# A change to a kernel

A Trainium2 kernel in Tile. Each change is traced through the code before it is run; then its result is given, and at the end why.

## The reference

~~~python
import jax, jax.numpy as jnp
from jax import lax
import numpy as np
D_MODEL = 1024
BATCH = 1
SEQ = 1024
DEPTH = 1
EPS = 1e-6
POOL_WINDOWS = (2, 4, 8, 16)
N_POOL_GROUPS = len(POOL_WINDOWS)
POOL_WIDTH = D_MODEL // 2
POOL_GC = POOL_WIDTH // N_POOL_GROUPS
HEAD_DIM = 64
N_Q_HEADS = (D_MODEL // 2) // HEAD_DIM
N_KV_HEADS = 2
GROUP = N_Q_HEADS // N_KV_HEADS
ATTN_WIDTH = N_Q_HEADS * HEAD_DIM
KV_WIDTH = N_KV_HEADS * HEAD_DIM
WINDOW = 128
BLOCK = 128
NEG_INF = -1e30
ROPE_THETA = 500000.0
ROT_DIM = HEAD_DIM // 4
N_BRANCHES = 2
GATE_WIDTH = N_BRANCHES * D_MODEL
IN_SPLITS = (POOL_WIDTH, POOL_WIDTH + ATTN_WIDTH, POOL_WIDTH + ATTN_WIDTH + KV_WIDTH,
             POOL_WIDTH + ATTN_WIDTH + 2 * KV_WIDTH)
IN_WIDTH = POOL_WIDTH + ATTN_WIDTH + 2 * KV_WIDTH + GATE_WIDTH
D_FF = 4 * D_MODEL
kernel_name = "hybrid_pool_swa_sink_gated_block"
def _rmsnorm(x, g):
    xf = x.astype(jnp.float32)
    r = lax.rsqrt(jnp.mean(xf * xf, axis=-1, keepdims=True) + EPS)
    return (xf * r * g.astype(jnp.float32)).astype(x.dtype)
def _partial_rotary(t, cos, sin):
    half = ROT_DIM // 2
    t1 = t[..., :half]
    t2 = t[..., half:ROT_DIM]
    c = cos[None, :, None, :].astype(t.dtype)
    s = sin[None, :, None, :].astype(t.dtype)
    return jnp.concatenate([t1 * c - t2 * s, t2 * c + t1 * s, t[..., ROT_DIM:]], axis=-1)
def _multiscale_pool(u, w_pool, pool_scale):
    B, S, _ = u.shape
    uf = u.astype(jnp.float32)
    cs = jnp.pad(jnp.cumsum(uf, axis=1), ((0, 0), (1, 0), (0, 0)))
    t = jnp.arange(S)
    pooled = []
    for gi, w in enumerate(POOL_WINDOWS):
        c = cs[..., gi * POOL_GC:(gi + 1) * POOL_GC]
        upper = c[:, 1:]
        lower = jnp.pad(c[:, :S + 1 - w], ((0, 0), (w - 1, 0), (0, 0)))
        count = jnp.minimum(t + 1, w).astype(jnp.float32)[None, :, None]
        pooled.append((upper - lower) / count)
    pooled = jnp.stack(pooled, axis=2)
    diff = (pooled - uf.reshape(B, S, N_POOL_GROUPS, POOL_GC)).astype(u.dtype)
    mixed = jnp.einsum('bsgc,gcd->bsgd', diff, w_pool)
    return mixed.reshape(B, S, POOL_WIDTH) * pool_scale
def _sliding_window_sink_attention(q, k, v, sinks):
    B, S = q.shape[0], q.shape[1]
    nb = S // BLOCK
    qb = q.reshape(B, nb, BLOCK, N_KV_HEADS, GROUP, HEAD_DIM)
    def with_prev(t):
        tb = t.reshape(B, nb, BLOCK, N_KV_HEADS, HEAD_DIM)
        prev = jnp.pad(tb[:, :-1], ((0, 0), (1, 0), (0, 0), (0, 0), (0, 0)))
        return jnp.concatenate([prev, tb], axis=2)
    kk = with_prev(k)
    vv = with_prev(v)
    scale = HEAD_DIM ** -0.5
    s = jnp.einsum('bnqhgd,bnkhd->bnhgqk', qb, kk).astype(jnp.float32) * scale
    qi = jnp.arange(BLOCK)[:, None]
    kj = jnp.arange(2 * BLOCK)[None, :]
    rel = qi + BLOCK - kj
    band = (rel >= 0) & (rel < WINDOW)
    has_prev = (jnp.arange(nb) > 0)[:, None, None] | (kj >= BLOCK)[None]
    valid = band[None] & has_prev
    s = jnp.where(valid[None, :, None, None], s, NEG_INF)
    sink = jnp.broadcast_to(sinks.astype(jnp.float32).reshape(1, 1, N_KV_HEADS, GROUP, 1, 1),
                            s.shape[:-1] + (1,))
    p = jax.nn.softmax(jnp.concatenate([s, sink], axis=-1), axis=-1)[..., :-1]
    o = jnp.einsum('bnhgqk,bnkhd->bnqhgd', p.astype(v.dtype), vv)
    return o.reshape(B, S, ATTN_WIDTH)
def setup_inputs(seed: int = 0) -> dict:
    key = jax.random.key(seed)
    ks = jax.random.split(key, 16)
    nrm = jax.random.normal
    f32 = jnp.float32
    def gain(k):
        return 1.0 + 0.1 * nrm(k, (DEPTH, D_MODEL), f32)
    return {
        "x": nrm(ks[0], (BATCH, SEQ, D_MODEL), f32),
        "g_mix_pre": gain(ks[1]),
        "w_in": nrm(ks[2], (DEPTH, D_MODEL, IN_WIDTH), f32) * D_MODEL ** -0.5,
        "b_in": 0.02 * nrm(ks[3], (DEPTH, IN_WIDTH), f32),
        "w_pool": nrm(ks[4], (DEPTH, N_POOL_GROUPS, POOL_GC, POOL_GC), f32) * POOL_GC ** -0.5,
        "pool_scale": 1.0 + 0.1 * nrm(ks[5], (DEPTH, POOL_WIDTH), f32),
        "attn_sinks": 0.5 * nrm(ks[6], (DEPTH, N_Q_HEADS), f32),
        "w_branch_pool": nrm(ks[7], (DEPTH, POOL_WIDTH, D_MODEL), f32) * POOL_WIDTH ** -0.5,
        "w_branch_attn": nrm(ks[8], (DEPTH, ATTN_WIDTH, D_MODEL), f32) * ATTN_WIDTH ** -0.5,
        "w_out": nrm(ks[9], (DEPTH, D_MODEL, D_MODEL), f32) * D_MODEL ** -0.5,
        "g_mix_post": gain(ks[10]),
        "g_mlp_pre": gain(ks[11]),
        "w_up": nrm(ks[12], (DEPTH, D_MODEL, D_FF), f32) * D_MODEL ** -0.5,
        "w_down": nrm(ks[13], (DEPTH, D_FF, D_MODEL), f32) * D_FF ** -0.5,
        "g_mlp_post": gain(ks[14]),
    }
def reference(x, g_mix_pre, w_in, b_in, w_pool, pool_scale, attn_sinks, w_branch_pool,
              w_branch_attn, w_out, g_mix_post, g_mlp_pre, w_up, w_down, g_mlp_post):
    B, S, _ = x.shape
    pos = jnp.arange(S, dtype=jnp.float32)
    inv_freq = ROPE_THETA ** (-jnp.arange(0, ROT_DIM, 2, dtype=jnp.float32) / ROT_DIM)
    ang = pos[:, None] * inv_freq[None, :]
    cos, sin = jnp.cos(ang), jnp.sin(ang)
    for l in range(DEPTH):
        h = _rmsnorm(x, g_mix_pre[l])
        proj = jnp.einsum('bsd,de->bse', h, w_in[l]) + b_in[l]
        u_pool, q, k, v, gates = jnp.split(proj, IN_SPLITS, axis=-1)
        y_pool = _multiscale_pool(u_pool, w_pool[l], pool_scale[l])
        q = _partial_rotary(q.reshape(B, S, N_Q_HEADS, HEAD_DIM), cos, sin)
        k = _partial_rotary(k.reshape(B, S, N_KV_HEADS, HEAD_DIM), cos, sin)
        v = v.reshape(B, S, N_KV_HEADS, HEAD_DIM)
        y_attn = _sliding_window_sink_attention(
            q.reshape(B, S, N_KV_HEADS, GROUP, HEAD_DIM), k, v, attn_sinks[l])
        g = jax.nn.sigmoid(gates.astype(jnp.float32)).astype(x.dtype)
        g_pool, g_attn = g[..., :D_MODEL], g[..., D_MODEL:]
        merged = (g_pool * jnp.einsum('bsc,cd->bsd', y_pool, w_branch_pool[l])
                  + g_attn * jnp.einsum('bsc,cd->bsd', y_attn, w_branch_attn[l]))
        mix = jnp.einsum('bsd,de->bse', merged, w_out[l])
        x = x + _rmsnorm(mix, g_mix_post[l])
        h2 = _rmsnorm(x, g_mlp_pre[l])
        ff = jnp.einsum('bsf,fd->bsd',
                        jnp.square(jax.nn.relu(jnp.einsum('bsd,df->bsf', h2, w_up[l]))), w_down[l])
        x = x + _rmsnorm(ff, g_mlp_post[l])
    return x
_drawn_inputs = setup_inputs
def setup_inputs(seed=0):
    import zlib
    import numpy as np
    out = dict(_drawn_inputs(seed))
    spreads = {}
    factors = {'b_in': 3.3, 'attn_sinks': 8.0}
    for name, (base, spread) in spreads.items():
        noise = np.random.default_rng([zlib.crc32(name.encode()), seed]).standard_normal(out[name].shape)
        drawn = base * np.exp(spread * noise) if base else spread * noise
        out[name] = __import__('jax').numpy.asarray(drawn.astype(out[name].dtype))
    for name, factor in factors.items():
        out[name] = (out[name] * factor).astype(out[name].dtype)
    return out
~~~

## The kernel

This version passes the check below. Parts that the changes do not touch are left out, as marked.

~~~python
import numpy as np
from contextlib import ExitStack, nullcontext
import concourse.bass as bass
import concourse.tile as tile
from concourse import mybir
from concourse._compat import with_exitstack
F32 = mybir.dt.float32
F32R = mybir.dt.float32r
AF = mybir.ActivationFunctionType
ALU = mybir.AluOpType
AX = mybir.AxisListType
P = 128
S = 1024
# ... lines 14 to 23 left out
F = 4096
NF = F // P
# ... lines 26 to 40 left out
def block_kernel(ctx: ExitStack, tc, xt, x, consts, vecs, sinks, b_qkv, g_post, g_mlp, g_mlp_post,
# ... lines 42 to 45 left out
    bcp = ctx.enter_context(tc.tile_pool(name="bcp", bufs=2))
# ... lines 47 to 53 left out
    def nm(s):
        cnt[0] += 1
        return f"{s}_{cnt[0]}"
    def stage(shape):
        return st.tile([P] + shape, F32, tag="st", name=nm("st"))
    def wslot(shape):
        return wp.tile([P] + shape, F32R, tag="wh", name=nm("wh"))
    yp_pool = tc.tile_pool(name="yy", bufs=4, side="right")
    yy = yp_pool.__enter__()
    ga_ = ctx.enter_context(tc.tile_pool(name="ga", bufs=6))
    ap_pool = tc.tile_pool(name="ap", bufs=1)
    ap_ = ap_pool.__enter__()
    def at(tag, bufs, shape, dt=F32):
        return ap_.tile([P] + shape, dt, tag=tag, name=nm(tag), bufs=bufs)
# ... lines 68 to 73 left out
    def f32(ap):
        return ap.bitcast(F32)
    def split(hi, lo, src, eng=dve, first=None):
        if first is None:
            act.copy(hi, src)
        else:
            first.tensor_copy(hi, src)
        return eng.tensor_tensor(lo, src, f32(hi), ALU.subtract)
# ... lines 82 to 138 left out
    xpool = tc.tile_pool(name="xp", bufs=16, side="right", reuse_waits="tile")
# ... lines 140 to 159 left out
    def scaled(t, xs, gk, th, a, b):
        src = xs[:, th * 512 + a:th * 512 + b]
        act.activation(t[:, 0, a:b], src, AF.Identity, scale=gk)
        dve.scalar_tensor_tensor(t[:, 1, a:b], src, gk, f32(t[:, 0, a:b]), ALU.mult, ALU.subtract)
    later = []
# ... lines 165 to 169 left out
    for k in range(NK):
# ... lines 171 to 191 left out
        if k % 2 == 0:
            wkv.append(ga_.tile([P, 2, 2, 256], F32R, tag="ga", name=nm("wkv")))
        kv = wkv[-1]
        first = k == 0
# ... lines 196 to 303 left out
    def score(n, g):
# ... lines 305 to 309 left out
        s4 = scores[n][:, :, 2 * g:2 * g + 2, :]
# ... lines 311 to 321 left out
    def score_prev(n, g):
        s4, other = prev.pop((n, g))
# ... lines 324 to 343 left out
    def attend_t(n):
        s8 = scores.pop(n)
        pt = [at("s4", 4, [NH, P], F32R) for _ in range(2)]
        bs = bank("sc", [2, 4, P])
# ... lines 348 to 403 left out
    class Pairs:
# ... lines 405 to 415 left out
        def operand(self, p, i):
            r0, r1_ = self.raw[2 * p], self.raw.get(2 * p + 1)
            if i in (5, 6, 3):
                if p not in self.sums:
                    self.sums[p] = ga_.tile([P, 2, 4, P], F32, tag="ga", name=nm("ws"))
                    dve.tensor_tensor(self.sums[p][:, 0], r1_[:, :4], r1_[:, 4:], ALU.add)
                src, s2 = self.sums[p][:, 0], self.sums[p][:, 1]
                if i == 6:
                    dve.tensor_tensor(s2, src, r0[:, :4], ALU.subtract)
                    src = s2
                elif i == 3:
                    src = r0[:, 4:]
                    dve.tensor_tensor(src, src, s2, ALU.subtract)
            elif i == 7:
                src = r0[:, :4]
                dve.tensor_tensor(src, r0[:, :4], r1_[:, :4], ALU.subtract)
            else:
                src = r0[:, :4] if i == 1 else r0[:, 4:] if i == 2 else r1_[:, 4:]
# ... lines 434 to 457 left out
        def mm(self, b, p, i, kts=range(4), after=False):
# ... lines 459 to 472 left out
        def start(self, p, b, src=None):
# ... lines 474 to 562 left out
    def wb_mm(gi):
        whi, wlo = wb[gi]
        t = ga_.tile([P, D], F32, tag="ga", name=nm("wt"))
        bs = [bank("mm") for _ in range(2)]
# ... lines 567 to 579 left out
    def others():
# ... lines 581 to 601 left out
        steps = [(p, i) for p in spilled + (6, 7) for i in (1, 2)]
# ... lines 603 to 631 left out
    def chain_steps(gis):
        for gi in gis:
            f, step = chains[gi]
# ... lines 635 to 656 left out
        w, (t, step) = WINDOWS[gi], chains.pop(gi)
# ... lines 658 to 703 left out
        for names, src in zip((("T1", "T3"), ("T4", "T2")), raw_x.pop(kt)):
# ... lines 705 to 822 left out
    gp_pool = tc.tile_pool(name="gp", bufs=17, reuse_waits="tile")
# ... lines 824 to 826 left out
    def gr(shape):
        return gp.tile([P] + shape, F32R, tag="g", name=nm("gr"))
# ... lines 829 to 844 left out
        gt.m1(6, bank("mm"), ga_.tile([P, S], F32, tag="ga", name=nm("f0")))
        gt.split37(8, wslot)
        gt.split56(8, wslot)
        gt.m1(7, bank("mm"), ga_.tile([P, S], F32, tag="ga", name=nm("f0")))
# ... lines 849 to 942 left out
        gt.mm(gt.chain[0], 0, 6, after=True)
# ... lines 944 to 949 left out
        gt.mm(gt.chain[0], 0, 7, after=True)
# ... lines 951 to 987 left out
                attn_hi("B11", (0, 0), yp_tile)
# ... lines 989 to 1032 left out
    def ba_mm(b, p, i, after=False):
# ... lines 1034 to 1044 left out
        ba_mm(b, p, 2, after=True)
# ... lines 1046 to 1061 left out
        ba_mm(b, p, 4, after=True)
# ... lines 1063 to 1065 left out
        ba_mm(b, p, 3, after=True)
        dve.tensor_tensor(f, f, b, ALU.add)
        dve.tensor_tensor(z[:, V], z[:, V], f, ALU.mult)
    with tc.manual_schedule(engines=MANUAL):
# ... lines 1070 to 1077 left out
        act.copy(f1[:, V], c)
        dve.tensor_tensor(f1[:, V], f1[:, V], e, ALU.add)
        gt.operand(7, 4)
        gt.mm(c, 6, 4, after=True)
        dve.tensor_tensor(u2, u2, b6, ALU.add)
        attn_block("B21", (0, 1), yp_tile)
        act.copy(f1[:, U], c)
        gt.mm(e, 6, 3, after=True)
# ... lines 1086 to 1093 left out
        attn_hi("T1", (0, 0), gr)
# ... lines 1095 to 1100 left out
        gt.mm(b7, 7, 4, after=True)
# ... lines 1102 to 1108 left out
        gt.mm(b5, 7, 3, after=True)
# ... lines 1110 to 1116 left out
        for p in range(4):
# ... lines 1118 to 1135 left out
            else:
                pool_split(POOLS[p - 1], gr if p == 3 else yp_tile)
            ba_m6(p)
            if p == 0:
                attn_block("T4", (0, 1), yp_tile)
                attn_block("B22", (1, 1), ar)
# ... lines 1142 to 1158 left out
    def parts(hi, lo):
        return hi, lo
    def flip(dst, src):
        act.activation(dst, src, AF.Identity, scale=-1.0)
    def split_half(tile_, src):
        t = tile_([2, 512])
        split(t[:, 0, :], t[:, 1, :], src)
        return t[:, 0, :], t[:, 1, :]
    def merged(m):
        zp = zm[m]
        first, second = zp[:, :512], zp[:, 512:]
        if m < 4:
            if m % 2 == 0:
                s3raw.append(ga_.tile([P, 2, 512], F32, tag="ga", name=nm("s3")))
            Am["A11"][m] = split_half(gr, first)
            dve.tensor_tensor(s3raw[m // 2][:, m % 2, :], first, second, ALU.subtract)
        else:
            k = m - 4
            s2, s1 = zm[k][:, :512], zm[k][:, 512:]
            Am["A12"][k] = split_half(ar, first)
            dve.tensor_tensor(s1, second, s1, ALU.subtract)
            dve.tensor_tensor(s2, s2, s1, ALU.add)
    def sum4(k):
        first = zm[4 + k][:, :512]
        dve.tensor_tensor(first, zm[k][:, :512], first, ALU.subtract)
    def wo_rows(c, h, j):
        return w_o[4 * h + 2 * c:4 * h + 2 * c + 2].rearrange("k p n -> p k n")[:, :, 512 * j:512 * j + 512]
    def wo_split(name, c, src, tile_):
        hi, lo = tile_(name + "h"), tile_(name + "l")
        split(hi, lo, flat(src))
# ... lines 1189 to 1191 left out
    def wo_raw(name, c, tile_):
        h, j = {"B11": (0, 0), "B12": (0, 1), "B21": (1, 0), "B22": (1, 1)}[name]
# ... lines 1194 to 1196 left out
    def wo_add(t, name, c):
        h, j = {"B11": (0, 0), "B12": (0, 1), "B21": (1, 0), "B22": (1, 1)}[name]
# ... lines 1199 to 1208 left out
    def bp_split(m):
        t = wslot([2, 4, P])
        w_of[m] = t[:, 0], t[:, 1]
        split(*w_of[m], wraw_of.pop(m))
    def bp_mul(m):
# ... lines 1214 to 1218 left out
        zm.append(zp)
    b11 = {}
    with tc.manual_schedule(engines=MANUAL):
# ... lines 1222 to 1225 left out
        for m in range(8):
# ... lines 1227 to 1242 left out
            if m == 1:
                q1 = [wo_raw("B11", c, wraw) for c in range(2)]
                for c in range(2):
                    wo_add(q1[c], "B12", c)
            if m in (4, 5):
                b11[m - 4] = wo_raw("B11", m - 4, stage)
            if m in (5, 6):
                wo_split("B11", m - 5, b11[m - 5], wo_early)
    xpool.__exit__(None, None, None)
    xqpool = tc.tile_pool(name="xq", bufs=4, side="right", reuse_waits="tile")
    xq = xqpool.__enter__()
    opool = tc.tile_pool(name="wo", bufs=12, side="right", reuse_waits="tile")
# ... lines 1255 to 1259 left out
    b21 = [wo_raw("B21", c, stage) for c in range(2)]
# ... lines 1261 to 1273 left out
    def wo_mm(bs, a, w, after=False):
        for t in range(4):
            for k in range(4):
                for j, (ah, wh) in enumerate(PASSES):
                    pe.matmul(bs[t], Am[a][k][ah][:, t * P:(t + 1) * P], Wm[w][k][wh],
                              start=not after and k == 0 and j == 0, stop=k == 3 and j == 2, skip_group_check=after)
            yield t
    osq = sp.tile([P, 2, NT], F32, tag="osq", name="osq", bufs=1)
    nsq = sp.tile([P, NT], F32, tag="nsq", name="nsq", bufs=1)
    orr = sp.tile([P, NT], F32, tag="orr", name="orr", bufs=1)
    ort = sp.tile([P, 7, NT], F32, tag="ort", name="ort", bufs=1)
# ... lines 1285 to 1315 left out
    def build_first(kt, h):
# ... lines 1317 to 1319 left out
        t = gr([2, 512])
# ... lines 1321 to 1324 left out
        X["B21" if h else "B11"][kt] = t
    def tr_second(kt):
        return tr_block(1, kt), tr_block(1, 4 + kt)
    def build_second(kt, b12, b22):
        tmp = ga_.tile([P, 2, 512], F32, tag="ga", name=nm("tt"))
# ... lines 1330 to 1339 left out
        X["B22"][kt] = t
        both_splits("T3", "T2", kt, tmp)
        dve.tensor_tensor(r21, r21, t2, ALU.subtract)
    def both_splits(n1, n2, kt, src):
        hi, lo = (yy.tile([P, 2, 512], F32R, tag="y", name=nm(n1)) if kt == 0 else
                  fp.tile([P, 2, 512], F32R, tag="T", name=nm(n1)) for _ in range(2))
        split(flat(hi), flat(lo), flat(src))
        for i, n in enumerate((n1, n2)):
# ... lines 1348 to 1353 left out
    def up_close0(m, f):
        act.activation(f[:, 512:], f[:, 512:], AF.Relu)
        act.activation(f, f, AF.Square)
        def store():
            g = f_odd.pop(m + 1)
            t = g32([2, 512])
            s2 = t[:, 1, :]
            s4 = (g32([S]) if m < 2 * NF0 else bcp.tile([P, S], F32, tag="bc", name=nm("s4")))[:, :512]
            dve.tensor_tensor(t[:, 0, :], f[:, 512:], g[:, 512:], ALU.add)
            dve.tensor_tensor(t[:, 1, :], t[:, 0, :], f[:, :512], ALU.subtract)
            dve.tensor_tensor(f[:, 512:], f[:, :512], f[:, 512:], ALU.subtract)
            dve.tensor_tensor(s4, g[:, :512], t[:, 1, :], ALU.subtract)
# ... lines 1366 to 1390 stand in the diff
    def up_close1(m, f):
        act.activation(f, f, AF.Relu)
        up_square(m, f)
# ... lines 1394 to 1401 stand in the diff
        up_square(m, f)
    def up_big(shape):
        return xq.tile([P] + shape, F32R, tag="x1", name=nm("wx"))
    up = Pairs(w_up, up_big, lambda: g32([S]), up_close_first, up_close0, up_close1, up_close_third)
    X = up.X
    with tc.manual_schedule(engines=MANUAL):
# ... lines 1408 to 1410 left out
        q3 = [wo_raw("B12", c, wraw) for c in range(2)]
        for c in range(2):
            wo_add(q3[c], "B22", c)
        for t in wo_mm(bm, "A11", "B11"):
            if t == 0:
                wo_split("B21", 0, b21[0], wo_tile)
            elif t == 1:
                wo_split("B21", 1, b21[1], wo_tile)
            else:
                wo_split("Q1", t - 2, q1[t - 2], wo_tile)
                wo_add(q1[t - 2], "B22", t - 2)
            ct[4 + t] = xq.tile([P, D], F32, tag="x1", name=nm("c2"))
            act.copy(ct[4 + t][:, :512], bm[t])
        flip(gpost_b[:, 512:], gpost_b[:, 512:])
        def s12(k):
            hi, lo = gr([D]), gr([D])
            split(hi, lo, zm[k])
            Am["S2"][k] = hi[:, :512], lo[:, :512]
            Am["S1"][k] = hi[:, 512:], lo[:, 512:]
        b22 = [wo_raw("B22", c, stage) for c in range(2)]
# ... lines 1431 to 1433 left out
        for t in wo_mm(bm, "A12", "B21", True):
            ct[t] = yy.tile([P, D], F32, tag="y", name=nm("c1"))
            act.copy(ct[t][:, :512], bm[t])
            sum4(t)
        for c in range(2):
            wo_split("B22", c, b22[c], wo_tile)
        ba = [bank("at") for _ in range(4)]
        for t in wo_mm(ba, "S1", "Q1"):
            act.copy(ct[4 + t][:, 512:], ba[t])
            Am["A22"][t] = split_half(ar, zm[4 + t][:, 512:])
            if t < 2:
                wo_split("Q2", t, q1[t], wo_tile)
                wo_add(q1[t], "B21", t)
            else:
                for k in (2 * t - 4, 2 * t - 3):
                    Am["S4"][k] = split_half(gr, zm[4 + k][:, :512])
# ... lines 1450 to 1453 left out
        for t in wo_mm(bm, "S2", "Q2"):
# ... lines 1455 to 1458 left out
            Am["S3"][t] = split_half(gr, s3raw[t // 2][:, t % 2, :])
# ... lines 1460 to 1463 left out
    with tc.manual_schedule(engines={mybir.EngineType.PE}):
        for n in range(4):
            load_res(n)
        for t in wo_mm(ba, "S4", "B22", True):
# ... lines 1468 to 1513 left out
                out_add(5)
    opool.__exit__(None, None, None)
    fpool = tc.tile_pool(name="fp", bufs=12, side="right", reuse_waits="tile")
# ... lines 1517 to 1523 stand in the diff
    f_rows = f_dram.rearrange("(s k) p c n -> s c p k n", k=2)
    early_raw, opers = {}, {}
    def f_block(c, s_):
        return f_rows[s_, c]
    def w_block(name, s_):
        h, dj = B_OF[name]
        return w_rows[s_, h][:, :, dj * 512:(dj + 1) * 512]
    def m1_late(p):
        up.m1(p, bank("mm"), bcp.tile([P, S], F32, tag="bc", name=nm("f0")) if p < 6 else None)
# ... lines 1533 to 1593 left out
    for p in range(1, NP):
        first = p < NF0
        last = p == NP - 1
        for i in (6, 5, 7, 4, 3) if first else (1, 6, 2, 7, 5, 4, 3) if last else (1, 6, 2, 5, 7, 4, 3):
            up.operand(p, i)
        if p == NP - 1:
            for s_, (ft, wt) in ((0, (stage([2, 512]), stage([2, 512]))), (1, (stage([2, 512]), g32([2, 512]))),
                                 (2, (g32([2, 512]), g32([2, 512])))):
                nc.sync.dma_start(ft, f_block(A_OF[1], s_))
                nc.sync.dma_start(wt, w_block("B11", s_))
                early_raw[s_] = ft, wt
            fo = wslot([2, 512]), wslot([2, 512])
            split(*fo, early_raw[0][0])
            wo_ = gr([2, 512]), gr([2, 512])
            split(*wo_, early_raw[0][1])
            opers[1, 0] = fo, wo_
        if p < NP - 1:
            load_pair(p + 1)
        if last:
            up.m1(p, bank("at"))
        elif first:
# ... lines 1615 to 1620 left out
        if last:
            b6 = bank("at")
            up.mm(b6, p, 6)
        elif not first:
# ... lines 1625 to 1628 left out
        if last:
# ... lines 1630 to 1632 left out
        if not first:
# ... lines 1634 to 1642 left out
    rpool = tc.tile_pool(name="rp", bufs=24, side="right", reuse_waits="tile")
    rp = rpool.__enter__()
    dl = ctx.enter_context(tc.tile_pool(name="dl", bufs=16, reuse_waits="tile"))
    def acc4(name):
        return [dl.tile([P, 512], F32, tag="acc", name=nm(name), bufs=8) for _ in range(4)]
    def raw_tile_of(shape):
        return dl.tile([P] + shape, F32, tag="raw", name=nm("raw"), bufs=4)
    def raw_tile():
        return raw_tile_of([2, 512])
    sq = sp.tile([P, 2, NT], F32, tag="fsq", name="fsq", bufs=1)
    rr = sp.tile([P, NT], F32, tag="frr", name="frr", bufs=1)
# ... lines 1654 to 1660 stand in the diff
        res[name, s_] = t
    behind = []
    def later(name, s_):
# ... lines 1664 to 1700 stand in the diff
    def halved(t):
        return t.rearrange("p k (a b) -> p (k a) b", b=256)
    def quarters(i, s_, ft, wt):
        fs, w = raw_tile_of([3, 256]), halved(wt)
        nc.sync.dma_start(fs, e_dram(i, s_))
        tt = res.pop(("T", s_))
        f2, w2 = [wslot([3, 256]) for _ in range(2)], [ar([4, 256]) for _ in range(2)]
        split(*f2, fs)
        split(*w2, tt)
        w1, f1 = [ar([4, 256]) for _ in range(2)], [wslot([4, 256]) for _ in range(2)]
        for k in (slice(2, 4), slice(0, 1)):
            split(w1[0][:, k, :], w1[1][:, k, :], w[:, k, :])
        split(*f1, halved(ft))
        opers[i, s_] = f1, f2, w1, w2
    PARTS = {1: (0, 0, 2, 0), 2: (0, 2, 2, 2), 3: (1, 2, 2, 3), 4: (0, 3, 3, 3), 5: (1, 0, 3, 0), 6: (1, 1, 3, 2),
             7: (0, 1, 3, 1)}
    ONTO = {2: (0, 0), 3: (0, 1), 4: (2, 0)}
    part = {}
    def block_of(t4, r, j):
# ... lines 1720 to 1751 stand in the diff
            for j, (fh, wh) in enumerate(PASSES):
                pe.matmul(bs[t], fo[fh][:, k2, t * P:(t + 1) * P], wo_[wh][:, k2, :],
                          start=not after and s2 == 0 and k2 == 0 and j == 0,
                          stop=(s2, k2) == last[:2] and j == 2, skip_group_check=after)
    def fin_sq(n, dj, v):
        squared.append(act.activation(junk, v, AF.Square, scale=ROOT_D, accum_out=sq[:, dj, n:n + 1]))
    def fin_gain(dj, o, v):
        dve.tensor_tensor(o, v, gfin_b[:, dj * 512:(dj + 1) * 512], ALU.mult)
    def fin_half(n, dj, v):
        fin_sq(n, dj, v)
        fin_gain(dj, v, v)
# ... lines 1763 to 1770 left out
    def square_x1(n):
        t = flat(raw_tile())
        nc.sync.dma_start(t, x1_dram[n])
        act.activation(t, t, AF.Square, scale=ROOT_D, accum_out=nsq[:, n:n + 1])
# ... lines 1775 to 1782 left out
    def fin_out(n, hv):
        if n not in xf:
            read_x1(n, stage([2, 512]))
        for dj in (1, 0):
            o = xf[n][:, dj, :]
            dve.scalar_tensor_tensor(o, hv[dj][n % 4], rr[:, n:n + 1], o, ALU.mult, ALU.add)
            (nc.scalar if dj and n == NT - 1 else nc.sync).dma_start(out[n][:, dj * 512:(dj + 1) * 512], o)
    def last_tile(i, n, b, order):
        t = n - 4
        sums = small(2, "sq")
        b2 = bank("at", [256])
        for h, o in ((0, b[:, :256]), (1, b2)):
            c = slice(h * 256, (h + 1) * 256)
            for s2, k2, _ in order:
                fo, wo_ = opers[i, s2]
                for j, (fh, wh) in enumerate(PASSES):
                    pe.matmul(o, fo[fh][:, k2, t * P:(t + 1) * P], wo_[wh][:, k2, c],
                              start=h == 1 and k2 == 0 and j == 0, stop=k2 == 1 and j == 2, skip_group_check=h == 0)
# ... lines 1801 to 1804 left out
            act.activation(junk[:, c], u[t][:, c], AF.Square, scale=ROOT_D, accum_out=sums[:, h:h + 1])
        e = small()[:, :1]
        dve.tensor_tensor(e, sq[:, 1, n:n + 1], sums[:, 0:1], ALU.add)
        s, ms, r, t2 = (small()[:, :1] for _ in range(4))
        act.activation(s, sums[:, 1:2], AF.Sqrt, bias=e)
        dve.scalar_tensor_tensor(c11[t], u[t], -0.5, gfin_b[:, :512], ALU.mult, ALU.mult)
        dve.tensor_tensor(ms, sums[:, 1:2], e, ALU.add)
        dve.reciprocal(r, s)
        dve.scalar_tensor_tensor(t2, r, r, ms, ALU.mult, ALU.mult)
        dve.scalar_tensor_tensor(t2, t2, 3.0, r, ALU.subtract, ALU.mult)
        xo = flat(xf[n])
        for q, a, b_, h in ((nc.scalar, 512, 1024, v[t]), (nc.sync, 0, 256, c11[t][:, :256]),
                            (nc.scalar, 256, 512, c11[t][:, 256:])):
# ... lines 1818 to 1831 stand in the diff
        dve.tensor_tensor(v[t], v[t], u[t], ALU.add)
        fin_half(t, 1, c12[t])
        if t == 3:
            add_eps(slice(0, 4), 1)
            rsqrt_sum(rr[:, 0:4], sq[:, 0, 0:4], sq[:, 1, 0:4], 4)
    def after_seventh(t, b):
# ... lines 1838 to 1840 left out
        if t == 3:
            dve.scalar_tensor_tensor(v[t], v[t], -0.5, gfin_b[:, 512:], ALU.mult, ALU.mult)
            add_eps(slice(4, NT), 1)
            for n in range(4, NT):
# ... lines 1845 to 1914 stand in the diff
                if t == 3:
                    down_mm(i, s_, bs, False, late[:-2], late[-3])
                    with tc.manual_schedule(engines=CORE):
                        last_tile(i, n, bs[t], late[-2:])
                    continue
                down_mm(i, s_, bs, False, late)
                dve.tensor_tensor(u[t], u[t], bs[t], ALU.add)
                fin_sq(n, 0, u[t])
                fin_gain(0, c11[t], u[t])
                rsqrt_sum(rr[:, n:n + 1], sq[:, 0, n:n + 1], sq[:, 1, n:n + 1])
                fin_out(n, (c11, v))
# ... lines 1926 to 1933 stand in the diff
    f = np.float32
    c = np.ascontiguousarray
    w_in, b_in = a["w_in"][0], a["b_in"][0]
    q = w_in[:, 512:1024].reshape(D, NH, HD)[:, HEAD_ORDER, :].reshape(D, 512)
# ... lines 1938 to 1951 left out
    vecs = np.concatenate([
        a["g_mix_pre"][0].reshape(8, P).T,
        b_in[:512].reshape(4, P).T,
        b_in[1280:].reshape(16, P).T,
        a["pool_scale"][0].reshape(4, P).T,
        np.ones((P, 1), f),
    ], axis=1)
    return [
        ("xt", c(x.T).reshape(NK, P, S)),
# ... lines 1961 to 1975 left out
        ("w_up", fm(a["w_up"][0], NF)),
        ("w_dn", a["w_down"][0].reshape(NF, P, D)),
    ]
def kernel(**inputs):
# ... lines 1980 to 1983 left out
    for name, arr in _layout(inputs):
        arrays[f"in_{name}_dram"] = np.ascontiguousarray(arr)
        args.append(nc.dram_tensor(f"in_{name}_dram", arr.shape, F32, kind="ExternalInput").ap())
# ... lines 1987 to 1993 stand in the diff
    r = run_bass_kernel_spmd(nc, [arrays], core_ids=[0])
    return r.results[0]["out_0_dram"].reshape(1, S, D)
~~~

## The check

Each version is built for the chip and then run in the instruction-level simulator with its race detector on. The run must end, and the outputs must be finite and agree with the reference within bounds. A version can fail by a data race, a semaphore race, a deadlock, NaN or inf, wrong values, a read of memory that it has not written, or a refusal by the build. The simulator fills memory that was never written with NaN and refuses most reads of bytes that still belong to an earlier tile. Tile gives a tile its slot at its first write; tiles of one tag take their slots in the order in which the code first writes them, while other ready work may be reordered; a deadlock over slots is found when the kernel is built.

## Change 1, to the kernel above

~~~diff
--- before.py
+++ after.py
@@ -1366,25 +1366,27 @@
             fd = f_dram[m // 2]
             q = nc.sync if m < NF - 2 else nc.scalar
             if m // 2 % 2 == 0:
-                dve.tensor_tensor(s2[:, 256:], s2[:, :256], s2[:, 256:], ALU.subtract)
-                dve.tensor_tensor(g[:, 256:512], g[:, :256], g[:, 256:512], ALU.subtract)
-                q.dma_start(fd[:, 2, :], g[:, :512])
-                evens.extend((g[:, :512], s2))
+                for b in (t[:, 0, :], s2):
+                    dve.tensor_tensor(b[:, 256:], b[:, :256], b[:, 256:], ALU.subtract)
+                evens.append(t)
             else:
-                for i, b in ((2, g[:, :512]), (6, s2)):
-                    a = evens.pop(0)
+                t0 = evens.pop()
+                for i, a, b in ((5, t0[:, 0, :], t[:, 0, :]), (6, t0[:, 1, :], s2)):
                     e = g32([3, 256])
                     dve.tensor_tensor(e[:, 1, :], b[:, 256:], a[:, 256:], ALU.subtract)
                     dve.tensor_tensor(e[:, 0, :], e[:, 1, :], a[:, :256], ALU.add)
                     dve.tensor_tensor(e[:, 2, :], b[:, :256], e[:, 1, :], ALU.subtract)
                     q.dma_start(e_dram(i, m // 4), e)
-            q.dma_start(fd[:, 4:6, :], t)
-            q.dma_start(fd[:, 0:2, :], f.rearrange("p (a b) -> p a b", b=512))
-            q.dma_start(fd[:, 6, :], s4)
+            q.dma_start(fd[:, 5:7, :], t)
+            q.dma_start(fd[:, 0, :], f[:, :512])
+            for c, src in ((1, f[:, 512:]), (7, s4)):
+                parts = gr([2, 512])
+                split(parts[:, 0, :], parts[:, 1, :], src)
+                q.dma_start(fd[:, c:c + 2, :], f32(parts))
         stores.append(store)
     stores, evens = [], []
     def e_dram(i, s_):
-        return spill[NS * (i // 6) + s_][:, :768].rearrange("p (a b) -> p a b", b=256)
+        return spill[NS * (i - 5) + s_][:, :768].rearrange("p (a b) -> p a b", b=256)
     def flush():
         while stores:
             stores.pop()()
@@ -1394,8 +1396,7 @@
     def up_square(m, f):
         act.activation(f, f, AF.Square)
         f_odd[m] = f
-        j = 2 if m // 2 % 2 else 3
-        nc.scalar.dma_start(f_dram[m // 2][:, j:4, :], f.rearrange("p (a b) -> p a b", b=512)[:, j - 2:, :])
+        nc.scalar.dma_start(f_dram[m // 2][:, 3:5, :], f.rearrange("p (a b) -> p a b", b=512))
     def up_close_third(m, f, b):
         act.activation(f[:, :512], b, AF.Relu)
         act.activation(f[:, 512:], f[:, 512:], AF.Relu)
@@ -1517,7 +1518,8 @@
     fp = fpool.__enter__()
     NP = NF // 2
     NF0 = 7
-    A_OF = {1: 0, 7: 1, 2: 2, 4: 3, 5: 4, 6: 5, 3: 6}
+    A_OF = {1: 0, 7: 1, 2: 3, 4: 4, 5: 5, 6: 6, 3: 7}
+    WITH_PARTS = (7, 3)
     B_OF = {"B11": (0, 0), "B12": (0, 1), "B21": (1, 0), "B22": (1, 1)}
     NS = NF // 4
     w_rows = w_dn.rearrange("(s k h) p n -> s h p k n", k=2, h=2)
@@ -1654,7 +1656,7 @@
     junk = dl.tile([P, 512], F32, tag="junk", name="junk", bufs=1)
     res, xf = {}, {}
     def held(name, dt=F32):
-        return rp.tile([P, 2, 512], dt, tag="w", name=nm(name), bufs=20)
+        return rp.tile([P, 2, 512], dt, tag="w", name=nm(name))
     def resident(name, s_):
         t = held(name)
         nc.sync.dma_start(t, w_block(name, s_))
@@ -1664,37 +1666,45 @@
         with tc.issue_after(behind[0].ins):
             resident(name, s_)
     def operands(i, s_):
-        if i == 1 and s_ in early_raw:
+        if i in WITH_PARTS:
+            fo = wslot([2, 512]), wslot([2, 512])
+            for c, t in enumerate(fo):
+                behind[:] = [nc.sync.dma_start(f32(t), f_block(A_OF[i] + c, s_))]
+            ft = None
+        elif i == 1 and s_ in early_raw:
             ft, wt = early_raw[s_]
         else:
             ft = stage([2, 512]) if (i, s_) == (1, 3) else raw_tile()
             behind[:] = [nc.sync.dma_start(ft, f_block(A_OF[i], s_))]
             if i == 1:
                 resident("B11", s_)
-                if s_ - 3 in early_raw:
-                    resident("B11", s_ - 3)
-            wt = res["B21" if i == 2 else "B22" if i == 3 else "B12" if i == 7 else "B11", s_]
+        if i == 2:
+            wt = raw_tile()
+            nc.sync.dma_start(wt, w_block("B21", s_))
+        elif i != 1 or s_ not in early_raw:
+            wt = res["B22" if i == 3 else "B12" if i == 7 else "B11", s_]
         if i in HALVED:
             quarters(i, s_, ft, wt)
             return
         if i == PRODUCTS[-1] and s_ >= NS - 2:
             fo, wo_ = ([held("hold", F32R) for _ in range(2)] for _ in range(2))
         else:
-            fo = wslot([2, 512]), wslot([2, 512])
+            if ft is not None:
+                fo = wslot([2, 512]), wslot([2, 512])
             wo_ = ar([2, 512]), ar([2, 512])
-        split(*fo, ft)
+        if ft is not None:
+            split(*fo, ft)
         split(*wo_, wt)
         opers[i, s_] = fo, wo_
     def first_sum(s_):
         dve.tensor_tensor(res["B11", s_], res["B12", s_], res["B11", s_], ALU.subtract)
-    def next_sums(s_):
-        for n in ("B11", "B12"):
-            dve.tensor_tensor(res[n, s_], res["B22", s_], res[n, s_], ALU.subtract)
+    def next_sum(n, s_):
+        dve.tensor_tensor(res[n, s_], res["B22", s_], res[n, s_], ALU.subtract)
     def last_sum(s_):
         dve.tensor_tensor(res["B11", s_], res["B21", s_], res["B11", s_], ALU.subtract)
-    def quarter_sums(name, s_):
-        w = halved(res[name, s_])
-        tt = res["T", s_] = rp.tile([P, 4, 256], F32, tag="T", name=nm("T"), bufs=4)
+    def quarter_sums(s_):
+        w = halved(res["B11", s_])
+        tt = res["T", s_] = rp.tile([P, 4, 256], F32, tag="w", name=nm("T"))
         dve.tensor_tensor(tt[:, 0:2, :], w[:, 1::2, :], w[:, 0:2, :], ALU.subtract)
         dve.tensor_tensor(tt[:, 2, :], w[:, 3, :], tt[:, 0, :], ALU.subtract)
         dve.tensor_tensor(tt[:, 3, :], w[:, 2, :], tt[:, 2, :], ALU.subtract)
@@ -1720,32 +1730,39 @@
         return t4[:, r:r + 2, j * 256:j * 256 + 256]
     def quarters_mm(i, s_):
         o = opers[i, s_]
+        onto = ONTO if i == 6 else {}
         order = (5, 6, 3, 1, 7, 2, 4)
         if s_ == 0:
-            order = (5, 6, 1, 7, 3, 2, 4) if i == 2 else (5, 6, 1, 3, 7, 2, 4)
-            mine, other = ("mm", "at") if i == 2 else ("at", "mm")
+            order = (5, 6, 1, 7, 3, 2, 4) if i == 5 else (5, 6, 1, 3, 7, 2, 4)
+            mine, other = ("mm", "at") if i == 5 else ("at", "mm")
             for q in order:
                 part[q] = bank(other if q in ONTO else mine, [2, 256])
-                if q in ONTO:
+                if q in onto:
                     act.copy(part[q], block_of(u4, *ONTO[q]))
         for q in order:
             fs, fk, ws, wk = PARTS[q]
             for t in range(2):
                 for j, (fh, wh) in enumerate(PASSES):
                     pe.matmul(part[q][:, t, :], o[fs][fh][:, fk, t * P:(t + 1) * P], o[ws][wh][:, wk, :],
-                              start=q not in ONTO and (s_, t, j) == (0, 0, 0), stop=(s_, t, j) == (NS - 1, 1, 2),
-                              skip_group_check=q in ONTO)
-    def quarters_close(to):
+                              start=q not in onto and (s_, t, j) == (0, 0, 0), stop=(s_, t, j) == (NS - 1, 1, 2),
+                              skip_group_check=q in onto)
+    def quarters_close(i):
         (a, c), (d, e) = ([h[:, k] for k in range(2)] for h in (stage([2, 2, 256]), stage([2, 2, 256])))
+        t4 = u4 if i == 6 else v4
+        w = block_of(t4, 2, 1)
         act.copy(a, part[1])
         dve.tensor_tensor(c, a, part[6], ALU.add)
         dve.tensor_tensor(e, c, part[5], ALU.add)
-        w = block_of(to, 2, 1)
-        dve.tensor_tensor(w, block_of(u4, 2, 1), part[5], ALU.add)
-        dve.tensor_tensor(d, c, part[7], ALU.add)
+        if i == 6:
+            dve.tensor_tensor(w, w, part[5], ALU.add)
+            dve.tensor_tensor(d, c, part[7], ALU.add)
+        else:
+            dve.tensor_tensor(d, c, part[7], ALU.add)
+            dve.tensor_tensor(w, d, part[5], ALU.add)
         for q, s in ((3, e), (2, a), (4, d)):
-            dve.tensor_tensor(block_of(to, *ONTO[q]), s, part[q], ALU.add)
-        dve.tensor_tensor(w, w, d, ALU.add)
+            dve.tensor_tensor(block_of(t4, *ONTO[q]), s, part[q], ALU.add)
+        if i == 6:
+            dve.tensor_tensor(w, w, d, ALU.add)
     def down_mm(i, s_, bs, after, order, last=(NS - 1, 1)):
         for s2, k2, t in order:
             fo, wo_ = opers[i, s2]
@@ -1818,14 +1835,14 @@
             dve.scalar_tensor_tensor(xo[:, a:b_], h, t2, xo[:, a:b_], ALU.mult, ALU.add)
             q.dma_start(out[n][:, a:b_], xo[:, a:b_])
     PRODUCTS = (1, 2, 5, 3, 6, 7, 4)
-    HALVED = (2, 6)
+    HALVED = (5, 6)
     LATE = 3
     LATE_ORDER = ([(5, 0), (5, 1), (6, 0), (7, 0)], [(6, 1), (7, 1)], [(5, 2), (6, 2), (7, 2)],
                   [(4, 3), (5, 3), (6, 3), (7, 3)])
     steps = [(i, s_) for i in PRODUCTS for s_ in range(NS)]
-    u4, c4 = (dl.tile([P, 4, 512], F32, tag=n, name=n, bufs=1) for n in ("u4", "c4"))
-    u, c11 = ([t4[:, t, :] for t in range(4)] for t4 in (u4, c4))
-    v, c12 = acc4("v"), acc4("c12")
+    u4, v4 = (dl.tile([P, 4, 512], F32, tag=n, name=n, bufs=1) for n in ("u4", "v4"))
+    u, v = ([t4[:, t, :] for t in range(4)] for t4 in (u4, v4))
+    c11, c12 = acc4("c11"), acc4("c12")
     AHEAD = 2
     def after_sixth(t):
         dve.tensor_tensor(c12[t], c12[t], u[t], ALU.add)
@@ -1845,70 +1862,88 @@
                 load_x1(n)
         else:
             fin_gain(1, v[t], v[t])
-    TAGS = {1: ("at",) * 4, 5: ("at", "mm", "mm", "mm"), 7: ("mm", "at", "at", "at"), 4: ("at", "mm", "mm", "mm")}
+    TAGS = {1: ("at",) * 4, 3: ("at", "mm", "mm", "mm"), 7: ("mm", "at", "at", "at"), 4: ("at", "mm", "mm", "mm")}
     banks = {}
-    def extras(j):
+    LOADS = (("B11", 4, 3), ("B12", 5, 8), ("B22", 15, 8), ("B21", 41, 8))
+    def loads(j):
+        for name, first, n in LOADS:
+            if 0 <= j - first < n:
+                later(name, j - first)
+    def sums(j):
         def at(first):
             return 0 <= j - first < NS
-        if at(3):
-            later("B21", j - 3)
-        if at(4):
-            quarter_sums("B21", j - 4)
-        if at(11):
-            later("B12", j - 11)
-        if at(12):
-            first_sum(j - 12)
-        if at(16):
-            square_x1(j - 16)
+        if at(8):
+            first_sum(j - 8)
+        if at(9):
+            quarter_sums(j - 9)
         if at(18):
-            later("B22", j - 18)
-        if 17 <= j < 21:
-            fin_half(j - 17, 0, c11[j - 17])
-        if at(20):
-            next_sums(j - 20)
-        if at(26):
-            quarter_sums("B11", j - 26)
-        if j == 28:
+            next_sum("B12", j - 18)
+        if at(22):
+            next_sum("B11", j - 22)
+        if at(24):
+            quarter_sums(j - 24)
+        if at(42):
+            last_sum(j - 42)
+    def ends(j):
+        if 25 <= j < 29:
+            fin_half(j - 25, 0, c11[j - 25])
+        if 24 <= j < 24 + NS:
+            square_x1(j - 24)
+        if j == 36:
             scaled_eps()
         if 40 <= j < 44:
             after_sixth(j - 40)
-        if at(43):
-            later("B21", j - 43)
-        if at(44):
-            last_sum(j - 44)
-        if 44 <= j < 48:
-            fin_out(j - 44, (c11, c12))
+        if j in OUT_AT:
+            fin_out(OUT_AT.index(j), (c11, c12))
         if 48 <= j < 52:
             after_seventh(j - 48, banks[7][j - 48])
+    OUT_AT = (44, 45, 46, 47)
+    def ahead(j):
+        if j == 50:
+            operands(*steps[52])
+            operands(*steps[54])
+            operands(*steps[55])
+        elif j == 51:
+            operands(*steps[53])
+        elif j < 50:
+            operands(*steps[j + AHEAD])
     def down_step(j, i, s_):
         last = s_ == NS - 1
+        normal = [(s_, k2, t) for k2 in range(2) for t in range(4)]
         if i in HALVED and last:
             with tc.manual_schedule(engines=CORE):
                 quarters_mm(i, s_)
-                quarters_close(c4 if i == 2 else u4)
-        if j + AHEAD < len(steps):
-            operands(*steps[j + AHEAD])
+                quarters_close(i)
+            ahead(j)
+            sums(j)
+        elif i == 3 and last:
+            down_mm(i, s_, banks[i], False, normal)
+            for t in range(4):
+                dve.tensor_tensor(c12[t], v[t], banks[i][t], ALU.add)
+            ahead(j)
+            sums(j)
+        else:
+            sums(j)
+            ahead(j)
+        loads(j)
         if i in HALVED:
             if not last:
                 quarters_mm(i, s_)
-            extras(j)
+            ends(j)
             return
         if s_ == 0 and i in TAGS:
             banks[i] = [bank(tag) for tag in TAGS[i]]
-        bs = banks[5 if i == 3 else i]
-        if i != 4 or s_ < NS - LATE:
-            down_mm(i, s_, bs, i == 3, [(s_, k2, t) for k2 in range(2) for t in range(4)
-                                        if (i, s_, t) != (4, NS - LATE - 1, 3)])
-        extras(j)
+        bs = banks[1 if i == 2 else i]
+        if (i, s_) != (3, NS - 1) and (i != 4 or s_ < NS - LATE):
+            down_mm(i, s_, bs, i == 2, normal[:3] + normal[4:7] if (i, s_) == (4, NS - LATE - 1) else normal)
+        ends(j)
         if not last:
             return
         for t in range(4):
             if i == 1:
                 act.copy(u[t], bs[t])
-            elif i == 5:
-                act.copy(v[t], bs[t])
-            elif i == 3:
-                act.copy(c12[t], bs[t])
+            elif i == 2:
+                act.copy(c11[t], bs[t])
             elif i == 4:
                 n = 4 + t
                 late = [(s2, k2, t2) for s2, t2 in LATE_ORDER[t] for k2 in range(2)]
@@ -1926,8 +1961,9 @@
     with tc.manual_schedule(engines={mybir.EngineType.DVE}):
         for j in range(1, AHEAD):
             operands(*steps[j])
-        for j, step in enumerate(steps):
+        for j, step in enumerate(steps[:-1]):
             down_step(j, *step)
+    down_step(len(steps) - 1, *steps[-1])
     rpool.__exit__(None, None, None)
 def _layout(inputs):
     a = {k: np.asarray(v) for k, v in inputs.items()}
@@ -1987,7 +2023,7 @@
     x1 = nc.dram_tensor("x1_dram", (NT, P, D), F32, kind="Internal").ap()
     spill = nc.dram_tensor("spill_dram", (28, P, S), F32, kind="Internal").ap()
     wbp = nc.dram_tensor("wbp_dram", (8, P, 4, P), F32, kind="Internal").ap()
-    fd = nc.dram_tensor("f_dram", (NF // 2, P, 7, 512), F32, kind="Internal").ap()
+    fd = nc.dram_tensor("f_dram", (NF // 2, P, 9, 512), F32, kind="Internal").ap()
     out = nc.dram_tensor("out_0_dram", (NT, P, D), F32, kind="ExternalOutput").ap()
     with tile.TileContext(nc) as tc:
         block_kernel(tc, *args, x1, spill, wbp, fd, out)
~~~

### Trace

**Step 1. The hunks in order.**
- `store`: the even branch halves both halves of `t`. `evens` holds one `t`. `f_dram` channels become 0 = A11, 1-2 = parts of `f[:,512:]`, 5-6 = `t`, 7-8 = parts of `s4`. Two `gr` tiles are added per store.
- `e_dram`: row base is now `NS * (i - 5)`.
- `up_square`: always writes channels 3:5.
- `A_OF` is renumbered and `WITH_PARTS` is new.
- `held`: 24 slots of tag "w"; tag "T" merges into it.
- `operands`: products 7 and 3 load hi and lo by DMA into `wslot`; product 2 loads B21 into a raw tile.
- `next_sum`, `quarter_sums`, `quarters_mm` and `quarters_close` change; products 5 and 6 are halved.
- `v4` replaces `c4`, and `c11` moves to tag "acc".
- `TAGS`, loads, sums, ends and `ahead` are rescheduled. The last step leaves the DVE manual block.
- `f_dram` gets 9 channels.

**Step 2. Does every channel read hold the expected operand?** `t[:,0]` = A21+A22 (S1), `t[:,1]` = S1-A11 (S2), `f[:,512:]` = A11-A21 (S3), `s4` = A12-S2 (S4). `s4` is computed before the halving of `s2`, so it sees the unhalved value. Reads are 1→0, 7→1,2, 2→3, 4→4, 5→5, 6→6, 3→7,8. Writers are `fd[:, 0, :]`, `c:c + 2` with c=1 and 7, `3:5` and `5:7`. All nine channels are covered, and the largest slice, 7:9, fits the new extent of 9.

**Step 3. Halved operands in the spill.** For m=0, `t` is halved and appended; for m=2, `t0` is popped and `e` is built from the halved `a` and raw `b`, with the old formulas. `e_dram(5, s)` gives rows 0..7 and `e_dram(6, s)` rows 8..15, the rows used before. Local `parts` shadows a function that `store` does not call.

**Step 4. Tag "g", 17 slots: can two more tiles per store jam?** Old odd store at its first `e`: the previous g and t, then f, g, t, s4, e, which is 7. New at the same place: t0, f, g, t, s4, e, which is 6. At the first `parts`, t0's readers are already issued and g has no further compute reader. The second needs only `s4`, and the first drains by a DMA issued before it. The visible peak does not rise.

**Step 5. Are F32 DMAs into F32R tiles legal?** Both sides are F32 through `f32(t)` and `f32(parts)`, so no dtype cast reaches an SP or ACT queue, where the Trainium skill's DMA page allows none. `bitcast` on a whole tile already occurs through `split(hi, lo, zm[k])`. The stored hi and lo were written as F32R by `split`, so the bytes are rounded. Matmul then reads as F32R bytes whose last writer is typed F32. Whether the builder objects is not shown by any printed line; this remains a risk, not a finding.

**Step 6. Weight chain with numbers.** B11 s3..7 loads at j=1..5 by `operands`, s0..2 at j=4..6. B12 s loads at j=5+s. `first_sum` at 8+s gives B12-B11. `quarter_sums` at 9+s precedes `operands(5,s)` at 14+s. B22 loads at 15+s; `next_sum("B12")` at 18+s precedes `operands(7,s)` at 38+s. `next_sum("B11")` at 22+s follows the last read of T1 at 14+s. `operands(3,s)` reads B22 at 22+s. `quarter_sums` at 24+s precedes `operands(6,s)` at 30+s. B21 loads at 41+s; `last_sum` at 42+s follows 37, the last read for product 6. `operands(4,s)` runs at 46..49 for s0..3; at j=50 it takes s4, s6, s7, whose sums ran at 46, 48, 49; at j=51 it takes s5. `behind` is filled at j=1, ahead of `later` at j=4.

**Step 7. Slots of "w".** j=16: B11 8, B12 8, T 6, B22 1 = 23; `operands(5,2)` frees one and a load restores 23. j=21: 16 + 0 + 7 = 23. j=24: 16 + B22 s2..7 (6) + T 1 = 23. j=29: T s0..5 is 6, B22 is 1 until its operands: 23. j=30: seven T before `operands(6,0)`, 23. j=31: `ahead` comes before `sums`; T0 and T1 are gone, so T2..T7 give 22. At j=50, eight `hold` tiles are asked for when B12 and B21 are released and only B11 s4..7 live: 12, apart from omitted helpers. The limit of 24 is not passed.

**Step 8. PSUM.** Product 1 takes four "at". Product 2 continues with `start` False on the same banks; `act.copy(u[t], bs[t])` is issued between and Tile orders the write after that read. The bits remain set from product 1, so it adds: c11 = P1+P2. Product 5 takes 4 "mm" and 3 "at". With empty `onto`, each bank starts at (0,0,0); by the Trainium skill's PSUM page that clears the whole bank's bits, so t=1 overwrites on first touch and then accumulates. Product 3 takes 1 "at" and 3 "mm" after `quarters_close(5)`; product 6 takes 4 "at" and 3 "mm" after `c12` is formed. Product 7 takes 1 and 3, product 4 1 and 3, together 4 "mm" and 4 "at", the same bank tags as the old schedule.

**Step 9. Are the sums right?** `quarters_close(5)`: `w` = a+P6+P7+P5, and blocks (0,0), (0,1), (2,0) are a+P2, e+P3, d+P4; all of v4 is written. `c12` = v+P3 = P5+P3. Product 6 with `onto` copies u in, so u = P1+P6. `after_sixth` gives c12 = P1+P6+P5+P3 and v = P5+P1+P6. These are the old values. `quarters_close(6)` reads `w` before overwriting it.

**Step 10. Tail.** `fin_half` on c11 at 25..28 follows the copy at j=15. `square_x1` ends at 31, before `scaled_eps` at 36. `rr[0:4]` comes at j=43, before `fin_out` at 44..47. At s=4, `normal[:3] + normal[4:7]` drops t=3 for both k, which `LATE_ORDER[3]` restores with (4,3). Tile keeps data dependencies for the final step outside the DVE block.

**Step 11. New DMA into "wh".** `operands(3,s)` fills two slots at j=22+s; steps j, j+1 and j+2 hold six, the number held before. Each reuse waits on matmuls whose operands are fetched earlier in code order, so the sync queue sees no visible cycle.

**Step 12. Forecast.** Nothing printed closes on a fault. The riskiest new access is matmul reading parts loaded as F32; the bytes are closed by `split(parts[:, 0, :], parts[:, 1, :], src)`, the type rule is unseen. A slot cycle in omitted lines of the up phase comes second. A pass is expected.

Verdict before the run: it passes the check (chance of passing: 75 in 100).

### Result

The version passed the check. It also gave the right result on a Trainium2 chip.

## Why change 1 passed

A near version gave wrong values:

~~~text
output 0 (1, 1024, 1024): relative error 2.339e-01 (under 2e-2 is asked for); farthest at (0, 651, 348): 5.836807727813721 for 1.6362481117248535
~~~

From that version to this one (the hunks that bear on the fault; 16 others are left out):

~~~diff
--- before.py
+++ after.py
@@ -1843,7 +1863,7 @@
         else:
             fin_gain(1, v[t], v[t])
-    TAGS = {1: ("at",) * 4, 5: ("at", "mm", "mm", "mm"), 7: ("mm", "at", "at", "at"), 4: ("at", "mm", "mm", "mm")}
+    TAGS = {1: ("at",) * 4, 3: ("at", "mm", "mm", "mm"), 7: ("mm", "at", "at", "at"), 4: ("at", "mm", "mm", "mm")}
     banks = {}
-    LOADS = (("B21", 1, 8), ("B11", 8, 3), ("B12", 11, 8), ("B22", 18, 8), ("B21", 43, 8))
+    LOADS = (("B11", 4, 3), ("B12", 5, 8), ("B22", 15, 8), ("B21", 41, 8))
     def loads(j):
         for name, first, n in LOADS:
@@ -1853,19 +1873,19 @@
         def at(first):
             return 0 <= j - first < NS
-        if at(3):
-            quarter_sums("B21", j - 3)
-        if at(13):
-            first_sum(j - 13)
-        if at(21):
-            next_sum("B11", j - 21)
-        if at(23):
-            next_sum("B12", j - 23)
-        if at(26):
-            quarter_sums("B11", j - 26)
-        if at(44):
-            last_sum(j - 44)
+        if at(8):
+            first_sum(j - 8)
+        if at(9):
+            quarter_sums(j - 9)
+        if at(18):
+            next_sum("B12", j - 18)
+        if at(22):
+            next_sum("B11", j - 22)
+        if at(24):
+            quarter_sums(j - 24)
+        if at(42):
+            last_sum(j - 42)
     def ends(j):
-        if 17 <= j < 21:
-            fin_half(j - 17, 0, c11[j - 17])
+        if 25 <= j < 29:
+            fin_half(j - 25, 0, c11[j - 25])
         if 24 <= j < 24 + NS:
             square_x1(j - 24)
@@ -1878,5 +1898,5 @@
         if 48 <= j < 52:
             after_seventh(j - 48, banks[7][j - 48])
-    OUT_AT = (44, 45, 46, 52)
+    OUT_AT = (44, 45, 46, 47)
     def ahead(j):
         if j == 50:
~~~

The order is most easily broken at `ahead(50)`, which fetches `steps[55]`, operands (4,7), three steps earlier than a uniform lead of two. Product 4 needs `res["B11", 7]` to hold B21 minus the earlier sum before `split(*wo_, wt)` reads it. In this version `("B21", 41, 8)` loads s=7 at j=48, and `if at(42): last_sum(j - 42)` sums it at j=49. s=6 is summed at 48, s=4 at 46 and s=5 at 47, read at 51.

The near version had `("B21", 43, 8)` and `at(44)`. `last_sum(7)` ran at j=51, after `ahead(50)` had split the old value. Tile orders the later write behind that read, so there is no race, only a stale weight for slice 7. Slices 4 to 6 (48, 49, 50) were still in time, because `sums(j)` precedes `ahead(j)` there.

The message fits: row 651 is tile 5 and column 348 lies below 512, the quarter that product 4 completes through `u[t]`. It names only that farthest element, so the cause is read from the code.

The kernel before the change also used 44, but read (4,7) at j=53 by `operands(*steps[j + AHEAD])`. The deciding rule is from the code: Tile preserves the written order of dependent accesses and does not correct it.

The trace in hindsight. Step 6 decided it: "at j=50 it takes s4, s6, s7, whose sums ran at 46, 48, 49". Recounted, this holds and is exactly what the near version breaks; step 12 nevertheless ranked other risks above it.

Step 11 is false: "steps j, j+1 and j+2 hold six, the number held before". At j=22, steps 22 and 23 are halved with four `wslot` tiles each, so with two for (3,0) there are ten; the old schedule had six there. Its "no visible cycle" rested on the left-out `wp` size.

Step 4's peak and step 7's tail rested partly on left-out users. The pass settles step 5's type doubt for the builder and the feared slot cycles; the chip result was also right.

To carry over. When a prefetch schedule reads some slices earlier than the uniform lead, compare the step of each in-place weight sum with the step of that slice's operand split, including the last slice.
